# A change to a kernel

A Trainium2 kernel in Tile. Each change is traced through the code before it is run; then its result is given, and at the end why.

## The inputs

From the reference program:

~~~python
D_MODEL = 1024
BATCH = 1
SEQ = 1024
DEPTH = 2
CHUNK = 64
N_A_LAYERS = DEPTH // 2
N_B_LAYERS = DEPTH - N_A_LAYERS
A_HEADS = 8
A_HEAD_K = 128
A_HEAD_V = 128
A_QK_WIDTH = A_HEADS * A_HEAD_K
A_V_WIDTH = A_HEADS * A_HEAD_V
A_CONV = 4
A_CONV_WIDTH = 2 * A_QK_WIDTH + A_V_WIDTH
A_IN_WIDTH = 2 * A_QK_WIDTH + 2 * A_V_WIDTH + 2 * A_HEADS
B_HEADS = 16
B_HEAD_DIM = 64
B_WIDTH = B_HEADS * B_HEAD_DIM
LEFT_CHUNKS = 8
BAND = (LEFT_CHUNKS + 1) * CHUNK
REL_CLIP = 256
FFN_DIM = 2816
FFN_CONV = 3
EPS = 1e-6
NEG_INF = -1e30
kernel_name = "yoco_gdn_chunkattn_convffn"
_drawn_inputs = setup_inputs
def setup_inputs(seed: int = 0) -> dict:
    key = jax.random.key(seed)
    ks = jax.random.split(key, 22)
    def nrm(k, shape, scale):
        return jax.random.normal(k, shape, jnp.float32) * scale
    dt = jnp.exp(jax.random.uniform(ks[5], (N_A_LAYERS, A_HEADS), jnp.float32,
                                    minval=math.log(1e-3), maxval=math.log(1e-1)))
    return {
        "x": nrm(ks[0], (BATCH, SEQ, D_MODEL), 1.0),
        "a_norm": 1.0 + nrm(ks[1], (N_A_LAYERS, D_MODEL), 0.02),
        "a_w_in": nrm(ks[2], (N_A_LAYERS, D_MODEL, A_IN_WIDTH), D_MODEL ** -0.5),
        "a_conv": nrm(ks[3], (N_A_LAYERS, A_CONV, A_CONV_WIDTH), A_CONV ** -0.5),
        "a_A_log": jnp.log(jax.random.uniform(ks[4], (N_A_LAYERS, A_HEADS), jnp.float32, minval=1.0, maxval=16.0)),
        "a_dt_bias": dt + jnp.log(-jnp.expm1(-dt)),
        "a_out_norm": 1.0 + nrm(ks[6], (N_A_LAYERS, A_HEAD_V), 0.02),
        "a_w_out": nrm(ks[7], (N_A_LAYERS, A_V_WIDTH, D_MODEL), A_V_WIDTH ** -0.5),
        "kv_norm": 1.0 + nrm(ks[8], (D_MODEL,), 0.02),
        "w_kv": nrm(ks[9], (D_MODEL, 2 * B_WIDTH), D_MODEL ** -0.5),
        "b_norm": 1.0 + nrm(ks[10], (N_B_LAYERS, D_MODEL), 0.02),
        "b_w_q": nrm(ks[11], (N_B_LAYERS, D_MODEL, B_WIDTH), D_MODEL ** -0.5),
        "b_rel_bias": nrm(ks[12], (N_B_LAYERS, B_HEADS, 2 * REL_CLIP + 1), 0.1),
        "b_w_out": nrm(ks[13], (N_B_LAYERS, B_WIDTH, D_MODEL), B_WIDTH ** -0.5),
        "f_norm": 1.0 + nrm(ks[14], (DEPTH, D_MODEL), 0.02),
        "f_w_up": nrm(ks[15], (DEPTH, D_MODEL, 2 * FFN_DIM), D_MODEL ** -0.5),
        "f_conv": nrm(ks[16], (DEPTH, FFN_CONV, 2 * FFN_DIM), FFN_CONV ** -0.5),
        "f_conv_b": nrm(ks[17], (DEPTH, 2 * FFN_DIM), 0.01),
        "f_w_down": nrm(ks[18], (DEPTH, FFN_DIM, D_MODEL), FFN_DIM ** -0.5),
        "final_norm": 1.0 + nrm(ks[19], (D_MODEL,), 0.02),
    }
def setup_inputs(seed=0):
    import zlib
    import numpy as np
    out = dict(_drawn_inputs(seed))
    spreads = {}
    factors = {'a_out_norm': 4.458,
     'kv_norm': 8.0,
     'b_norm': 8.0,
     'b_rel_bias': 7.741,
     'f_norm': 2.961,
     'f_conv_b': 6.054,
     'final_norm': 2.838}
    for name, (base, spread) in spreads.items():
        noise = np.random.default_rng([zlib.crc32(name.encode()), seed]).standard_normal(out[name].shape)
        drawn = base * np.exp(spread * noise) if base else spread * noise
        out[name] = __import__('jax').numpy.asarray(drawn.astype(out[name].dtype))
    for name, factor in factors.items():
        out[name] = (out[name] * factor).astype(out[name].dtype)
    return out
~~~

## The kernel

This version passes the check below. Parts that the changes do not touch are left out, as marked.

~~~python
from collections import deque
from contextlib import ExitStack
import concourse.bass as bass
import concourse.tile as tile
from concourse import mybir
from concourse.masks import make_identity
from concourse._compat import with_exitstack
F32 = mybir.dt.float32
F32R = mybir.dt.float32r
I32 = mybir.dt.int32
AF = mybir.ActivationFunctionType
ALU = mybir.AluOpType
AX = mybir.AxisListType
P = 128
SEQ = 1024
KT = 8
HALF = 512
# ... lines 18 to 38 left out
):
    nc = tc.nc
    SB = dict(reuse_waits="tile")
    PS = dict(space=bass.MemoryType.PSUM, reuse_waits="tile")
# ... lines 43 to 57 left out
    g_f = take(16).rearrange("p (l k) -> p l k", l=2)
# ... lines 59 to 79 left out
    def split_w(raw, shape, fold=None, on_act=False):
        n = 4 if fold is not None and not on_act else min(env.get("cut", 1), shape[1])
        cut = [slice(i * shape[1] // n, (i + 1) * shape[1] // n) for i in range(n)]
        if on_act:
            for k in range(shape[1]):
                nc.scalar.activation(raw[:, k], raw[:, k], AF.Copy, scale=fold[:, k : k + 1])
        elif fold is not None:
            f = fold.rearrange("p (k o) -> p k o", o=1).broadcast_to(shape)
            for c in cut:
                nc.gpsimd.tensor_tensor(raw[:, c], raw[:, c], f[:, c], op=ALU.mult)
        hi = wp.tile(shape, F32R, name="whi", tag="whi")
        lo = wp.tile(shape, F32R, name="wlo", tag="wlo")
        nc.scalar.copy(hi, raw)
        for c in cut:
            nc.gpsimd.tensor_tensor(lo[:, c], raw[:, c], hi[:, c].bitcast(F32), op=ALU.subtract)
        return hi, lo
    def load_w(src, c0, k0=0, nk=KT, w=P, fold=None, on_act=False):
        shape = [P, nk, w]
        raw = wp.tile(shape, F32, name="wraw", tag="wraw", bufs=2)
        nc.sync.dma_start(out=raw, in_=src[k0 * P : (k0 + nk) * P, c0 : c0 + w].rearrange("(k p) m -> p k m", p=P))
        return split_w(raw, shape, fold, on_act)
# ... lines 101 to 174 left out
    class Flow(Weave):
        def __init__(self):
            super().__init__()
            self.T, self.free, self.aux = 0.0, dict(D=0.0, A=0.0, G=0.0), deque([[0.0], [0.0]])
# ... lines 179 to 186 left out
        def add(self, rank, lock, cond, gen, ready=None):
            self.items.append([rank, lock, cond, gen, ready])
            self.items.sort(key=lambda it: it[0])
        def pe(self, n, dt=0.22):
            self.T += n * dt
        def on(self, e, cost, after=0.0):
            self.sums = getattr(self, "sums", {}); self.sums[e] = self.sums.get(e, 0) + cost + .05
# ... lines 194 to 205 left out
        def bank(self):
            while self.aux[0][0] > self.T:
                yield min(self.aux[0][0], self.T + 1.0)
            self.aux.popleft()
            self.aux.append([1e9])
            return self.aux[-1]
# ... lines 212 to 250 left out
        def run(self, done):
            while not done():
                some = None
                held = set()
                for it in self.items:
                    rank, lock, cond, gen, ready = it
# ... lines 257 to 259 left out
                    if ready is None:
                        it[4] = ready = cond()
                    if ready is not None and ready + self.slack <= self.T and not self.full(rank):
                        some = it
# ... lines 264 to 282 left out
    def dense_gen(load, post):
        wt = load()
        for s in range(2):
            ps = pacc.tile([P, HALF], F32, name="acc", tag="acc", bufs=3)
# ... lines 287 to 290 left out
    def split_act(dst, src, s, k):
        nc.scalar.copy(dst[0][k][s], src)
        (nc.vector if k % 2 == 0 else nc.gpsimd).tensor_tensor(dst[1][k][s], src, dst[0][k][s].bitcast(F32), op=ALU.subtract)
# ... lines 294 to 296 left out
    env = {"acc": sum_in_acts}
    hp = wp = None
    def norm_steps(h, s, g, dst, keep=False, gap=False):
        run = env["run"](s) if "run" in env else None
        acc = run if run is not None else env["acc"](s)
        before = None
        for k in range(KT):
            sq = acc if k == 0 else env["tmp"]()
            nc.scalar.activation(sq, h[k][:, hs(s)], AF.Square)
            if before is not None:
                nc.vector.tensor_tensor(acc, acc, before, op=ALU.add)
            before = sq if k > 0 else None
            yield
        if run is not None:
            acc = env["acc"](s)
            nc.vector.tensor_tensor(acc, run, before, op=ALU.add)
            yield
        else:
            nc.vector.tensor_tensor(acc, acc, before, op=ALU.add)
            if gap:
                yield
        pss = env["aux"]("pss")
        for t in range(4):
            mm(pss[:, 2 * t : 2 * t + 2], acc[:, t * P : (t + 1) * P], ones[:, 0:2], start=True, stop=True)
        rs = rsn[:, s]
        nc.scalar.activation(rs, pss[:, 0:8], AF.Sqrt, scale=1.0 / SEQ, bias=epst)
        nc.vector.reciprocal(rs, rs)
# ... lines 324 to 330 stand in the diff
            mm(psb[:, t * P : (t + 1) * P], rs[:, 2 * t : 2 * t + 1].broadcast_to([P, P]), ident, start=True, stop=True)
        before = None
        for k in range(KT):
            t_ = h[k][:, hs(s)] if keep else env["tmp"]()
            if g is None:
                nc.vector.tensor_tensor(t_, psb[:, 0:HALF], h[k][:, hs(s)], op=ALU.mult)
            else:
                nc.vector.scalar_tensor_tensor(t_, h[k][:, hs(s)], g[:, k : k + 1], psb[:, 0:HALF], op0=ALU.mult, op1=ALU.mult)
            nc.scalar.copy(dst[0][k][s], t_)
            if before is not None:
                low(*before)
            before = t_, k
            yield
        low(*before)
    wv = None
    def queue_out(w, h, n, soon, d_r, residual, early, start_need, late_need, g, alloc, begin, begin_need, both, delay):
# ... lines 347 to 355 left out
        def go_on():
            begin()
# ... lines 358 to 362 left out
        def sums(jobs):
# ... lines 364 to 378 left out
        def first_parts():
            a, b = [load_w(w, m * P, nk=n) for m in range(2)]
            yield from sums([(a, 0, 0), (a, 0, 1), (b, 1, 0)])
            yield from sums([(b, 1, 1)])
        def part(m, halves):
            wt = load_w(w, m * P, nk=n)
            for s in halves:
                yield from sums([(wt, m, s)])
        def rest(s):
            w_ = 1024 // (KT - n)
            it = norm_steps(h, s, g, normed, keep=True)
            for c in range(KT - n):
                wt = load_w(w, c * w_, k0=n, nk=KT - n, w=w_)
                for m in range(c * w_ // P, (c + 1) * w_ // P):
# ... lines 393 to 397 left out
                    next(it)
            if s == 1:
                tails.append(it)
                return
            def go():
                t0 = wv.now
                next(it)
                yield
                wv.late.append((lambda: True, lambda: t0 + 3, it))
# ... lines 407 to 409 left out
        acts, normed = [[[[None, None] for _ in range(KT)] for _ in range(2)] for _ in range(2)]
# ... lines 411 to 420 left out
        return acts, normed, tails
    main_ps = ctx.enter_context(ExitStack())
    pacc = main_ps.enter_context(tc.tile_pool(name="pacc", bufs=3, **PS))
    pchain = main_ps.enter_context(tc.tile_pool(name="pchain", bufs=2, **PS))
    paux = main_ps.enter_context(tc.tile_pool(name="paux", bufs=2, **PS))
    pone = main_ps.enter_context(tc.tile_pool(name="pone", bufs=1, **PS))
# ... lines 427 to 434 left out
    with ExitStack() as ph:
        wp = ph.enter_context(tc.tile_pool(name="wp0", bufs=2, **SB))
        dp = ph.enter_context(tc.tile_pool(name="dp", bufs=1, **SB))
# ... lines 438 to 472 left out
        tiles = [0, 0]
        def units(s, wt, post):
            ps = pacc.tile([P, HALF], F32, name="acc", tag="acc", bufs=3)
# ... lines 476 to 485 left out
        def raw_tile(c0):
            raw = wp.tile([P, KT, P], F32, name="wraw", tag="wraw", bufs=2)
            nc.sync.dma_start(out=raw, in_=a_w_in[:, c0 : c0 + P].rearrange("(k p) m -> p k m", p=P))
            return raw
        def split_tile(raw):
            wt = split_w(raw, [P, KT, P])
            wv.on("G", 2.75, wv.on("A", 1.0))
            return wt
        def dense_tile(c0, post):
            raw = raw_tile(c0)
            yield
            wt = split_tile(raw)
# ... lines 498 to 631 left out
            at = dp.tile([P, 4, P], F32, name="at", tag="at", bufs=4)
# ... lines 633 to 705 left out
        def merge(t, j):
# ... lines 707 to 727 left out
            nc.scalar.copy(X, pm[:, :, 0:32])
# ... lines 729 to 744 left out
            for i in (1, 3):
                nc.scalar.copy(X[b[i]], pm[b[i], :, 0:32])
# ... lines 747 to 827 left out
        def finish(t, j):
# ... lines 829 to 833 left out
            for hd, vv in zip(hds, vvs):
# ... lines 835 to 846 left out
            for hd, vv in zip(hds, vvs):
# ... lines 848 to 851 left out
            for hd, vv in zip(hds, vvs):
# ... lines 853 to 915 left out
        def split_yt(yt, s, k):
            nc.scalar.copy(acts[0][k][s], yt)
# ... lines 918 to 923 left out
        def gate_z(hd):
            def post(s, ps):
                zt = dp.tile([P, HALF], F32, name="zt", tag="zt", bufs=3)
                nc.scalar.copy(zt, ps)
# ... lines 928 to 951 left out
        def load_gates():
            raw = dp.tile([P, KT, 16], F32, name="raw16", tag="at", bufs=4)
            w16 = dp.tile([P, KT, 32], F32R, name="w16", tag="ke", bufs=4)
            nc.sync.dma_start(out=raw, in_=a_w_in[:, 4096:4112].rearrange("(k p) m -> p k m", p=P))
            nc.scalar.copy(w16[:, :, 0:16], raw)
            nc.gpsimd.tensor_tensor(w16[:, :, 16:32], raw, w16[:, :, 0:16].bitcast(F32), op=ALU.subtract)
            gT = [dq.tile([32, HALF], F32, name="gT", tag="mn", bufs=8) for _ in range(2)]
            return w16, gT
        def project_gates(w16, gT, s):
            ps = pacc.tile([P, HALF], F32, name="accg", tag="acc", bufs=3)
# ... lines 962 to 964 left out
            nc.scalar.copy(gT[s], ps[0:32])
        def gates(gT):
# ... lines 967 to 969 left out
            nc.scalar.copy(ba, psg[:, :, 0:16])
# ... lines 971 to 989 left out
            nc.scalar.copy(gc.rearrange("p a c j -> p (a c j)"), psc[:, 0:128])
# ... lines 991 to 993 left out
            nc.scalar.copy(gr, pst[0:64, 0:128])
# ... lines 995 to 1005 left out
        def begin_input():
# ... lines 1007 to 1015 left out
            for s in range(2):
# ... lines 1017 to 1019 left out
                it = turn_x(s)
                for _ in range(3):
                    next(it)
                for n, (wt, post) in enumerate(zip(wts, posts)):
                    ps = pacc.tile([P, HALF], F32, name="acc", tag="acc", bufs=3)
                    for i in range(KT):
                        dense(ps, wt, 0, xh, xl, FULL[i : i + 1], s, first=i == 0, last=i == KT - 1)
                        next(it, None)
# ... lines 1028 to 1051 left out
        env["tmp"] = lambda: dp.tile([P, HALF], F32, name="sq", tag="zt", bufs=3)
        env["run"] = lambda s: late.tile([P, HALF], F32, name="run", tag="run", bufs=1)
        env["aux"] = lambda name: pone.tile([P, HALF], F32, name=name, tag="pm")
        h, late = [], None
        def begin():
            nonlocal hp, late
            early_dp.close()
            late = ph.enter_context(tc.tile_pool(name="late", bufs=1, **SB))
            hp = ctx_h.enter_context(tc.tile_pool(name="hp", bufs=1, side="right", **SB))
            h.extend(hp.tile([P, SEQ], F32, name=f"h1_{k}", tag=f"h1_{k}") for k in range(KT))
            wv.mark("begun")
            return
            yield
# ... lines 1065 to 1073 left out
        its = {}
        def out_tile(m, s):
            shape = [P, KT, P]
            raw = wp.tile(shape, F32, name="wraw", tag="wraw", bufs=2)
            nc.sync.dma_start(out=raw, in_=a_w_out[:, m * P : (m + 1) * P].rearrange("(k p) m -> p k m", p=P))
# ... lines 1079 to 1081 left out
            wt = split_tile(raw)
            yield 1
            ps = pacc.tile([P, HALF], F32, name="acco", tag="acc", bufs=3)
# ... lines 1085 to 1092 left out
            def then():
                nc.scalar.dma_start(out=quarter(d_r0, m, s), in_=h[m][:, hs(s)])
                if m == 0:
                    its[s] = norm_steps(h, s, g_f[:, 0], normed, keep=True)
                next(its[s])
                wv.on("D", 0.75, wv.on("A", 0.65))
                if m == KT - 1:
                    next(its[s])
                    t0 = wv.on("D", 0.65)
                    if s == 1:
                        tails.append(its[s])
                    else:
                        wv.add(1, "normed", lambda: t0 + 0.5, tail(its[s]))
            wv.later(wv.on("D", 0.7), then)
            yield
        def tail(it):
            for _ in it:
                yield wv.T + 1.2
        env["cut"] = 4
        ORDER = [(w[0], int(w[1])) for w in "k0 k1 k2 k3 q0 q1 k4 q2 q3 k5 v0 v1 k6 v2 v3 k7 q4 q5 q6 q7 v4 v5 v6 v7".split()]
# ... lines 1113 to 1129 left out
        with tc.manual_schedule(engines={mybir.EngineType.PE, mybir.EngineType.DVE, mybir.EngineType.Activation}):
            tails = []
            acts, normed = [[[[None, None] for _ in range(KT)] for _ in range(2)] for _ in range(2)]
# ... lines 1133 to 1148 left out
            wv.add(0, "begin", wv.when(*[(w, hd, 1) for w in ("prep", "merged") for hd in range(4, 8)]), begin())
# ... lines 1150 to 1158 left out
            env["cut"] = 1
            del env["run"]
    def two_tiles(wts, tail):
        pss = [[pacc.tile([P, HALF], F32, name="acc", tag="u", bufs=4) for _ in range(2)] for _ in wts]
        for s in range(2):
            for n, (ps, wt) in enumerate(zip(pss, wts)):
# ... lines 1165 to 1171 left out
    def ffn(layer, h, hp, xs, tail, d_r, last):
        w_up, w_dn = f_w_up[layer], f_w_down[layer]
        sub, add = ALU.subtract, ALU.add
        tt = lambda eng, o, a, b, op: eng.tensor_tensor(o, a, b, op=op)
        d_c = d_r if layer == 0 else {(c, s, u): dram.tile([P, SEQ], F32, name=f"d_c{c}{s}{u}") for c in range(2) for s in range(2) for u in range(2)}
        d_e = [dram.tile([P, SEQ], F32, name=f"d_e{layer}_{u}") for u in range(2)]
        left, right = ExitStack(), ExitStack()
        tp = left.enter_context(tc.tile_pool(name=f"ft{layer}", bufs=1, **SB))
        wf = right.enter_context(tc.tile_pool(name=f"fw{layer}", bufs=1, side="right", **SB))
        wd = right.enter_context(tc.tile_pool(name=f"fd{layer}", bufs=1, side="right", **SB))
        ctx_x = ExitStack()
        xt = ctx_x.enter_context(tc.tile_pool(name=f"xt{layer}", bufs=1, **SB))
        NG = 9
        RINGS = dict(u=3, d=2, e=2)
        seq, jobs = [], {}
        def at(i, f, rank=1):
            jobs.setdefault(max(i, 0), []).append((rank, f))
        def cut_high(src, ring, copy=nc.scalar.copy):
            hi, lo = [(wd if ring == "e" else wf).tile([P, HALF], F32R, name=ring + x, tag=ring + x, bufs=RINGS[ring]) for x in "hl"]
            copy(hi, src)
            return hi, lo
        def cut_low(src, hi, lo, eng):
            tt(eng, lo, src, hi.bitcast(F32), sub)
        def cut(src, ring, copy=nc.scalar.copy):
            hi, lo = cut_high(src, ring, copy)
            cut_low(src, hi, lo, nc.gpsimd)
            return hi, lo
# ... lines 1199 to 1203 left out
        lo4, hi4 = range(4), range(4, 8)
        own = lambda ks, s: [(xs[0][k][s], xs[1][k][s]) for k in ks]
        more = lambda n: [tuple(xt.tile([P, HALF], F32R, name=f"x{n}{i}{k}", tag=f"x{n}{i}{k}") for i in "hl") for k in range(4)]
        X = {1: own(lo4, 0), 2: own(hi4, 0)}
        b = lambda k, s: h[k][:, hs(s)]
        def sums(n):
            for k in range(4):
# ... lines 1211 to 1217 stand in the diff
                    tt(nc.vector, b(4 + k, 0), b(4 + k, 0), b(k, 0), sub)
        place = {7: lambda k: b(k, 1), 6: lambda k: b(k, 0), 5: lambda k: b(4 + k, 1), 4: lambda k: b(4 + k, 0)}
        def highs(n):
            if n == 7:
                X[7] = [tuple(actp.tile([P, HALF], F32R, name=f"x7{i}{k}", tag=f"x{i}{k}_1") for i in "hl") for k in range(4)]
            for k in range(4):
                nc.scalar.copy(X[n][k][0], place[n](k))
        def lows(n):
            for k in range(4):
                tt(nc.vector, X[n][k][1], place[n](k), X[n][k][0].bitcast(F32), sub)
        raw, ops = {}, {}
        def room(j, q):
            tag = {(2, 12): "dh", (1, 21): "a21", (1, 22): "a22"}.get((j, q), f"r{q}")
            return (wd if tag[0] == "a" else wf).tile([P, 4, P], F32, name=f"r{q}", tag=tag, bufs=1 if tag == "r12" or tag[0] == "a" else 2)
# ... lines 1232 to 1238 stand in the diff
            a = lambda q: raw[j, q]
            if (j, n) in summed:
                return
            summed.add((j, n))
            if n == 7:
                tt(nc.vector, a(21), a(11), a(21), sub)
            elif n == 6:
                tt(nc.vector, a(21), a(22), a(21), sub)
            elif n == 5:
                tt(nc.vector, a(11), a(21), a(11), add)
            elif n == 3:
                tt(nc.vector, a(12), a(12), a(21), sub)
        def operand(j, n, lo=True):
# ... lines 1252 to 1258 stand in the diff
        pre, conv_t, hid, keep, bank = {}, {}, {}, {}, {}
        def new_pre(j, v):
            if (j, v) not in pre:
                pre[j, v] = tp.tile([P, SEQ], F32, name="gv"[v] + "pre", tag="gv"[v] + "pre")
            return pre[j, v]
        def taps(j, v, step, c0=0, c1=SEQ):
            w, m = cf[:, layer, FP * v + j, :], FP * v + j
            if (j, v) not in conv_t:
                if v == 0:
                    conv_t[j, v] = tp.tile([P, SEQ], F32, name="gate", tag="gate")
                else:
                    conv_t[j, v] = hp.tile([P, SEQ], F32, name="val", tag=f"h{layer + 1}_{j % 4}")
            t_, p_ = conv_t[j, v], pre[j, v]
            if step == 0:
                nc.scalar.activation(t_[:, c0:c1], p_[:, c0:c1], AF.Identity, scale=w[:, 2:3], bias=cfb[:, layer, m : m + 1])
            else:
                a = max(c0, step)
                nc.vector.scalar_tensor_tensor(t_[:, a:c1], p_[:, a - step : c1 - step], w[:, 2 - step : 3 - step], t_[:, a:c1], op0=ALU.mult, op1=ALU.add)
        def silu(j, c0=0, c1=SEQ):
            nc.scalar.activation(conv_t[j, 0][:, c0:c1], conv_t[j, 0][:, c0:c1], AF.Silu)
        def gated(j, c0=0, c1=SEQ):
            tt(nc.vector, conv_t[j, 1][:, c0:c1], conv_t[j, 1][:, c0:c1], conv_t[j, 0][:, c0:c1], ALU.mult)
        def hidden(j, c0=0, c1=SEQ):
            if j not in hid:
                if j == FP - 1:
                    hid[j] = [fin.tile([P, SEQ], F32R, name=f"hid{i}", tag=f"hid{i}") for i in "hl"]
                else:
                    room_ = {18: (5, 6), 19: (7, 2), 20: (3, 4)}[j]
                    hid[j] = [hp.tile([P, SEQ], F32R, name=f"hid{i}", tag=f"h{layer + 1}_{n}") for n, i in zip(room_, "hl")]
            (hh, hl), v_ = hid[j], conv_t[j, 1]
            nc.scalar.copy(hh[:, c0:c1], v_[:, c0:c1])
            tt(nc.vector, hl[:, c0:c1], v_[:, c0:c1], hh[:, c0:c1].bitcast(F32), sub)
        def product(j, n):
            o = {2: 1, 4: 7, 3: 5}.get(n, n)
            if n == 1 and j < 3:
                bank[j, n] = pacc.tile([P, SEQ], F32, name="pu1", tag="d", bufs=2)[:, 0:HALF]
            elif o == n:
                bank[j, n] = pacc.tile([P, HALF], F32, name=f"pu{n}", tag="u", bufs=4)
            for k in range(4):
                triple(bank[j, o], ops[j, n], X[n][k], kc[k], o == n and k == 0, k == 3)
        def after(j, n):
            p_ = bank[j, {2: 1, 4: 7, 3: 5}.get(n, n)]
            if n == 1:
                keep[j] = tp.tile([P, HALF], F32, name="keep", tag="keep", bufs=2)
                nc.scalar.copy(keep[j], p_)
            elif n == 6:
                tt(nc.vector, keep[j], p_, keep[j], add)
                keep[j, 7] = tp.tile([P, HALF], F32, name="keep7", tag="keep7")
                tt(nc.vector, keep[j, 7], bank[j, 7], keep[j], add)
            elif n == 5:
                tt(nc.vector, new_pre(j, 1)[:, HALF:SEQ], p_, keep[j, 7], add)
            elif n == 2:
                nc.scalar.copy(new_pre(j, 0)[:, 0:HALF], p_)
            elif n == 4:
                tt(nc.vector, new_pre(j, 1)[:, 0:HALF], p_, keep[j], add)
            elif n == 3:
                tt(nc.vector, new_pre(j, 0)[:, HALF:SEQ], p_, keep[j], add)
        pos = {}
        ORDER = 1, 2, 5, 3, 6, 7, 4
        def step(key, f):
            pos[key] = len(seq)
# ... lines 1320 to 1328 stand in the diff
                    X[3] = own(hi4, 1)
# ... lines 1330 to 1347 stand in the diff
            for g in range(NG):
                for n, o in zip(ORDER, (2, 3, 5, 6, 8, 9, 11) if g == 0 else (-2, 0, 2, 4, 6, 8, 10)):
                    if c == 7 * (2 * g + 1) + 6 + o:
                        step(("d", g, n), lambda g=g, n=n: second(g, n))
        end, fin_at = pos[FP - 1, 7], pos["d", NG - 1, 4]
        early = pos["p", 1, 3]
        for i, (j, n) in due.items():
# ... lines 1355 to 1357 left out
                at(i - 2, lambda low=low: low[0](), 2.5)
            else:
                at(i - 2, lambda j=j, n=n: operand(j, n), 1)
                if j > 3 and n in (6, 4):
                    at(i - 2, lambda j=j, n=n: left_sum(j, n - 1), 1.05)
            if n != 2 or j > 2:
                at(i + 1, lambda j=j, n=n: after(j, n), 0)
# ... lines 1365 to 1385 stand in the diff
            at(i, lambda q=q: load(*q), 3)
        for j in range(3, FP - 1):
            for q, s in ((21, 2), (11, 3), (22, 4), (12, 7)):
                at(pos[j, s], lambda j=j, q=q: load(j + 1, q), 3)
        v0, v1, v2, g0, g1, g2 = [(v, i) for v in (1, 0) for i in range(3)]
        when = {
            0: [(11, (g0,), 0), (12, (v0,), 0), (13, (v1,), 2), (13, (v2,), 2.7), (15, (g1, g2, silu), 2), (17, (gated,), 2)],
# ... lines 1393 to 1410 left out
        def open_fin():
            nonlocal fin
            ctx_x.close()
            fin = right.enter_context(tc.tile_pool(name=f"fin{layer}", bufs=1, side="right", **SB))
# ... lines 1415 to 1423 left out
        def weights(g, n, other=lambda: None):
            a = lambda q: araw[g, q]
            if n == 5:
                araw[g, 0] = wd.tile([P, HALF], F32, name="ay", tag="ay", bufs=1)
                tt(nc.vector, a(0), a(21), a(22), add)
            elif n == 3:
                tt(nc.vector, a(0), a(0), a(11), sub)
                tt(nc.vector, a(12), a(12), a(0), sub)
                other()
            elif n == 7:
                tt(nc.vector, a(21), a(11), a(21), sub)
            aops[g, n] = cut(a({1: 11, 2: 12, 5: 0, 3: 12, 6: 0, 7: 21, 4: 22}[n]), "d")
        def channels(g, n):
            b11, b12, b21, b22 = [conv_t[2 * g + k, 1][:, hs(s)] for k in range(2) for s in range(2)]
            if n == 5:
                tt(nc.vector, b11, b12, b11, sub)
            elif n == 6:
                tt(nc.vector, b11, b22, b11, sub)
            elif n == 7:
                tt(nc.vector, b12, b22, b12, sub)
            elif n == 4:
                tt(nc.vector, b21, b21, b11, sub)
            src = {1: b11, 2: b21, 5: b11, 3: b22, 6: b11, 7: b12, 4: b21}[n]
            bops[g, n] = cut_high(src, "e")
            if n != 3:
                cut_low(src, *bops[g, n], nc.gpsimd if n in (6, 7) else nc.vector)
            return lambda: cut_low(src, *bops[g, n], nc.vector)
        def second(g, n):
            new = n in (1, 5, 6)
            if new:
                banks[g] = [pacc.tile([P, SEQ], F32, name="pd", tag="d", bufs=2) for _ in range(2)]
            w_, x_ = (aops[g, n], bops[g, n]) if layer == 0 else (bops[g, n], aops[g, n])
            for f in range(4):
                triple(banks[g][f // 2][:, hs(f % 2)], w_, x_, kc[f], new, True)
        def drain(g, n):
            for u in range(2):
                ps = banks[g][u]
                if n in (6, 7):
                    t_ = stage[g, n, u] = stage[g, 3 if n == 6 else 5, u]
                    tt(nc.vector, t_, ps, t_, add)
                else:
                    t_ = stage[g, n, u] = hp.tile([P, SEQ], F32, name="stage", tag=f"h{layer + 1}_{4 + u + (0 if n in (1, 5) else 2)}")
                    nc.scalar.copy(t_, ps)
# ... lines 1467 to 1472 left out
        def send(g, n):
            for u in range(2):
                if g == 0 and (layer == 1 or n == 1):
                    nc.sync.dma_start(out=total(n, u), in_=stage[g, n, u])
                else:
                    nc.gpsimd.dma_start(out=total(n, u), in_=stage[g, n, u], accum_op=add)
        def load_e(u):
            stage["e", u] = hp.tile([P, SEQ], F32, name="stage", tag=f"h{layer + 1}_{(3, 4)[u]}")
            nc.sync.dma_start(out=stage["e", u], in_=d_e[u])
        def send_e(u, n):
            nc.gpsimd.dma_start(out=total(n, u), in_=stage["e", u], accum_op=add)
# ... lines 1484 to 1504 left out
        k0 = 2 * NG
        fw, fh, fps, norms = {}, {}, {}, []
        n0 = len(seq)
        slots = [(k, 1) for k in range(4)] + [(k, 1) for k in range(4, 8)] if layer == 0 else [(k, 0) for k in range(4)] + [(k, 1) for k in range(4)]
        last_at = [pos[FP - 1, s] for s in (3, 4, 5, 6)] + [end + 1] * 4
        if layer == 1:
# ... lines 1511 to 1513 left out
        def load_last(q):
            tag = ("a11", "a12", "r11", "r21", "r22", "r11", "r22", "r21")[q]
            wp_, bufs = (wd, 1) if tag[0] == "a" else (wf, 2)
            if layer == 0:
                t_ = wp_.tile([P, 4, P], F32, name="fr", tag=tag, bufs=bufs)
                nc.sync.dma_start(out=t_, in_=w_dn[k0 * P :, q * P : (q + 1) * P].rearrange("(k p) m -> p k m", p=P))
                t_ = t_.rearrange("p k m -> p (k m)")
            else:
                k, c = q // 2, q % 2
                t_ = wp_.tile([P, HALF], F32, name="fr", tag=tag, bufs=bufs)
                nc.sync.dma_start(out=t_, in_=w_dn[(k0 + k) * P : (k0 + k + 1) * P, hs(c)])
            fw[q] = t_
        def cut_last(q):
            k, s = slots[q]
            hi, lo = [actp.tile([P, HALF], F32R, name=f"f{x}{q}", tag=f"x{x}{k}_{s}") for x in "hl"]
            nc.scalar.copy(hi, fw[q])
# ... lines 1530 to 1535 left out
        if layer == 0:
            def part(s, m, ks):
                def f():
                    if ks[0] == 0:
                        if s == 0 and m > 3:
                            if m % 2 == 0:
                                fps["d"] = pacc.tile([P, SEQ], F32, name="pf", tag="d", bufs=2)
                            fps[s, m] = fps["d"][:, hs(m % 2)]
                        else:
                            fps[s, m] = pacc.tile([P, HALF], F32, name="pf", tag="u", bufs=4)
                    for k in ks:
                        triple(fps[s, m], fw[m], [t_[:, hs(s)] for t_ in hid[k0 + k]], kc[k], k == 0, k == 3)
# ... lines 1548 to 1550 left out
            def closing(s, m):
                def f():
                    tt(nc.vector, fh[m][:, hs(s)], fps[s, m], fh[m][:, hs(s)], add)
                    nc.sync.dma_start(out=d_h[m][:, hs(s)], in_=fh[m][:, hs(s)])
                    if m == 0:
                        norms.append(norm_steps(fh, s, None, last))
# ... lines 1557 to 1561 left out
            for m in range(KT):
                step(("f", 0, m, 0), part(0, m, range(3)))
            for m in range(KT):
                step(("f", 0, m), part(0, m, range(3, 4)))
            for m in range(KT):
                step(("f", 1, m), part(1, m, range(4)))
# ... lines 1568 to 1570 left out
            def fin_h():
# ... lines 1572 to 1577 left out
                def tmp():
                    rooms.append(rooms.pop(0))
                    return wf.tile([P, HALF], F32, name="nt", tag=rooms[-1], bufs=3)
                env["tmp"] = tmp
                env["acc"] = lambda s: wf.tile([P, HALF], F32, name="nacc", tag="dh", bufs=2)
                env["aux"] = lambda name: pacc.tile([P, SEQ], F32, name=name, tag="d", bufs=2)
            at(end, fin_h, 3)
        else:
# ... lines 1586 to 1599 left out
            def tile_of(t, ks):
                def f():
                    if ks[0] == 0:
                        if t in (0, 1, 4, 5):
                            ps = pacc.tile([P, SEQ], F32, name="pf", tag="d", bufs=2)
                            fps[t] = [ps[:, hs(c)] for c in range(2)]
                        else:
                            fps[t] = [pacc.tile([P, HALF], F32, name="pf", tag="u", bufs=4) for _ in range(2)]
                    for c in range(2):
# ... lines 1609 to 1611 left out
                        for k in ks:
                            hh, hl = [x_[:, t * P : (t + 1) * P] for x_ in hid[k0 + k]]
# ... lines 1614 to 1618 left out
            its = {}
            def closing(t):
                def f():
                    its[t] = last(t, fh[t], fin)
                    for c in range(2):
                        tt(nc.vector, fh[t][:, hs(c)], fps[t][c], fh[t][:, hs(c)], add)
                        if t == KT - 1:
                            if c == 0:
                                next(its[t - 1], None)
                            next(its[t])
                    if t < KT - 1:
                        next(its[t])
                        if t > 0:
                            next(its[t - 1], None)
                    else:
                        next(its[t], None)
                return f
            for t in range(4):
                step(("f", t, 0), tile_of(t, range(3)))
            for t in range(4):
                step(("f", t), tile_of(t, range(3, 4)))
            for t in range(4, KT):
                step(("f", t), tile_of(t, range(4)))
# ... lines 1642 to 1646 left out
        with tc.manual_schedule():
            for i in range(len(seq) + 8):
                for _, f in sorted(jobs.pop(i, ()), key=lambda j_: j_[0]):
# ... lines 1650 to 1657 left out
    pacc = main_ps.enter_context(tc.tile_pool(name="pacc1", bufs=1, **PS))
    env["aux"] = lambda name: pacc.tile([P, SEQ], F32, name=name, tag="d", bufs=2)
    d_h = [dram.tile([P, SEQ], F32, name=f"d_h{k}") for k in range(KT)]
    xb = ([[None, None] for _ in range(KT)], [[None, None] for _ in range(KT)])
    ctx_f, tail0 = ffn(0, h, hp, normed, tails[0], d_r0, xb)
    ctx_o = ctx.enter_context(ExitStack())
    wp = ctx_o.enter_context(tc.tile_pool(name="wp1", bufs=2, **SB))
# ... lines 1665 to 1670 left out
    with ExitStack() as ph:
        odd = ctx_o.enter_context(tc.tile_pool(name="bp1", bufs=1, **SB))
        bp = ph.enter_context(tc.tile_pool(name="bp", bufs=1, **SB))
        for _ in range(3):
            bp.tile([P, HALF], F32, name="vt", tag="vt", bufs=3)
        early_bp = ExitStack()
        even = early_bp.enter_context(tc.tile_pool(name="bp0", bufs=1, side="right", **SB))
        kvs = {}
        lows = {}
        def q_low(i):
            if i not in lows:
                lows[i] = [(odd if i else even).tile([P, SEQ], F32R, name=f"qL{a}", tag=f"qL{a}", bufs=1) for a in range(2)]
                for a in range(2):
                    nc.gpsimd.memset(lows[i][a][64 - 64 * a : 128 - 64 * a].bitcast(F32), 0.0)
            return lows[i]
        wv = Flow()
        def kv_tile(src, c0, g, post):
            shape = [P, KT, P]
            raw = wp.tile(shape, F32, name="wraw", tag="wraw", bufs=2)
            nc.sync.dma_start(out=raw, in_=src[:, c0 : c0 + P].rearrange("(k p) m -> p k m", p=P))
            yield
            wt = split_w(raw, shape, fold=g)
            wv.on("G", 2.75, wv.on("A", 1.0, wv.on("G", 2.6)))
            yield
            for s in range(2):
                ps = pacc.tile([P, HALF], F32, name="acc", tag="acc", bufs=3)
# ... lines 1697 to 1702 left out
        def queue_kv(p):
            own = [(slice(64 * a, 64 * a + 64), slice(64 - 64 * a, 128 - 64 * a)) for a in range(2)]
            kv = kvs[p] = {}
            def post_k(s, ps):
# ... lines 1707 to 1709 left out
                for a, (r, r2) in enumerate(own):
                    nc.scalar.copy(kA[a][r, c], ps[r])
# ... lines 1712 to 1732 left out
            def turn(s, vt):
# ... lines 1734 to 1739 left out
                for vs, src in views:
                    nc.scalar.copy(vs[:, :, 0:64], src)
                slot[0] = 1e9
                def low():
                    for vs, src in views:
                        nc.vector.tensor_tensor(vs[:, :, 64:128], src, vs[:, :, 0:64].bitcast(F32), op=ALU.subtract)
# ... lines 1746 to 1748 left out
            def post_v(s, ps):
# ... lines 1750 to 1752 left out
                nc.scalar.copy(vt, ps)
# ... lines 1754 to 1758 left out
            if p == 0:
                pss = next(first)
                for post, ps in zip((post_k, post_q), pss):
                    for s in range(2):
                        post(s, ps[s])
            for n, (src, c0, g, post) in enumerate(((w_kv, p * P, g_kv, post_k), (b_w_q, p * P, g_b, post_q), (w_kv, 1024 + p * P, g_kv, post_v))):
                if p > 0 or n == 2:
                    free = [] if p < 2 else [(("scored", "o")[n == 2], p - 2)]
                    wv.dense.append((lambda: True, there(*free), kv_tile(src, c0, g, post)))
# ... lines 1768 to 1770 left out
        def bias_tile(hd):
            b = bp.tile([P, 640], F32, name="bt", tag="bt", bufs=3)
            src = bass.AP(b_bias.tensor, b_bias.offset + hd * 767, [[1, P], [1, 640]])
            nc.sync.dma_start(out=b, in_=src)
# ... lines 1775 to 1777 left out
        live, sc_free, po_free, pts, shares = [0], [0.0], [0.0], deque(), deque()
# ... lines 1779 to 1789 left out
        def score(u, kv, a, t, bt):
# ... lines 1791 to 1795 left out
            k0 = (t - nk + 1) * P
            qs = slice(t * P, (t + 1) * P)
            kA, qA, qL = kv["k"], kv["q"], kv["ql"]
            for i in range(n):
                c = slice(k0 + i * w, k0 + (i + 1) * w)
# ... lines 1801 to 1838 left out
        def turn_run():
            for p, a, tp in units:
# ... lines 1841 to 1845 left out
                for b0 in range(0, len(blocks), 2):
# ... lines 1847 to 1866 left out
                    for s_, h_, l_ in v:
                        nc.scalar.copy(h_, s_)
# ... lines 1869 to 1877 left out
        def apply_run():
            left = sum(1 for _ in units)
            po = None
            while left:
# ... lines 1882 to 1886 left out
                if b0 == 0:
# ... lines 1888 to 1890 left out
                    po = pacc.tile([P, HALF], F32, name="poT", tag="po", bufs=1)
# ... lines 1892 to 1899 left out
                if ends:
                    left -= 1
                    tm = bp.tile([64, 256], F32, name="tm", tag="tm", bufs=2)
                    nc.scalar.copy(tm, po[0:64, 0:256])
# ... lines 1904 to 1929 left out
        env["tmp"] = spare
        env["aux"] = lambda name: pB.tile([P, HALF], F32, name=name, tag="pt", bufs=2)
        env["acc"] = sum_in_acts
        def early_o(k, s):
# ... lines 1934 to 1937 left out
            nc.scalar.copy(acts[0][k][s], yt)
# ... lines 1939 to 1944 left out
        acts, normed = [[[[None, None] for _ in range(KT)] for _ in range(2)] for _ in range(2)]
        def begin():
            nonlocal hp
            early_bp.close()
            hp = ctx_h.enter_context(tc.tile_pool(name="hp2", bufs=1, side="right", **SB))
            h.extend(hp.tile([P, SEQ], F32, name=f"h2_{k}", tag=f"h2_{k}") for k in range(KT))
            wv.mark("begun")
            return
            yield
        NO = 6
        def part_raw(m):
            raw = wp.tile([P, NO, P], F32, name="wraw", tag="wraw", bufs=2)
            nc.sync.dma_start(out=raw, in_=b_w_out[0 : NO * P, m * P : (m + 1) * P].rearrange("(k p) m -> p k m", p=P))
            return raw
        def part_split(raw):
            wt = split_w(raw, [P, NO, P])
# ... lines 1961 to 1971 left out
        def first_parts():
# ... lines 1973 to 1983 left out
            for n, (m, s, k) in enumerate(order):
# ... lines 1985 to 1989 left out
                if k == 0:
                    banks[m, s] = pacc.tile([P, HALF], F32, name="acco", tag="acc", bufs=3)
# ... lines 1992 to 1995 left out
        def part_units(wt, m, s):
            ps = pacc.tile([P, HALF], F32, name="acco", tag="acc", bufs=3)
# ... lines 1998 to 2003 left out
        def part(m, halves):
            raw = part_raw(m)
            load_h(m)
            yield
            wt = part_split(raw)
# ... lines 2009 to 2011 left out
        its = {}
        def rest(s):
# ... lines 2014 to 2023 left out
            for m in range(KT):
                c = m * P // w_
                ps = pacc.tile([P, HALF], F32, name="acco", tag="acc", bufs=3)
                for k in range(NO, KT):
                    dense(ps, wts[c], m * P - c * w_, *acts, [(k - NO, k)], s, first=k == NO, last=k == KT - 1)
                    if k < KT - 1:
                        yield
                if m == 0:
                    wts.append(split_w(raws[1], shape))
                    wv.on("G", 2.7, wv.on("A", 1.0))
                nc.vector.tensor_tensor(h[m][:, hs(s)], ps, h[m][:, hs(s)], op=ALU.add)
# ... lines 2035 to 2041 stand in the diff
                        if s == 1:
                            tails.append(its[s])
                        else:
                            wv.add(1, "normed", lambda t0=wv.T: t0 + 1.5, tail(its[s]))
                wv.later(wv.on("D", 0.7), then)
# ... lines 2047 to 2052 stand in the diff
        main_ps.close()
        pB = ph.enter_context(tc.tile_pool(name="pB", bufs=1, **PS))
        pacc = ph.enter_context(tc.tile_pool(name="paccB", bufs=1, **PS))
        env["cut"] = 4
        with tc.manual_schedule():
            for p in range(1, 8):
                queue_kv(p)
            wv.add(1, "score", lambda: 0.0, score_run())
# ... lines 2061 to 2064 left out
            wv.add(0, "begin", wv.when(("o", 6), ("act", 6, 0), ("act", 6, 1)), begin())
# ... lines 2066 to 2074 left out
        env["cut"] = 1
    ctx_o.close()
    pacc = ctx.enter_context(tc.tile_pool(name="pacc2", bufs=1, **PS))
    env["aux"] = lambda name: pacc.tile([P, SEQ], F32, name=name, tag="d", bufs=2)
# ... lines 2079 to 2103 left out
    ctx_f, _ = ffn(1, h, hp, normed, tails[0], d_r1, norm_out)
# ... lines 2105 to 2155 left out
~~~

## The check

Each version is built for the chip and then run in the instruction-level simulator with its race detector on. The run must end, and the outputs must be finite and agree with the reference within bounds. A version can fail by a data race, a semaphore race, a deadlock, NaN or inf, wrong values, a read of memory that it has not written, or a refusal by the build. The simulator fills memory that was never written with NaN and refuses most reads of bytes that still belong to an earlier tile. Tile gives a tile its slot at its first write; tiles of one tag take their slots in the order in which the code first writes them, while other ready work may be reordered; a deadlock over slots is found when the kernel is built.

## Change 1, to the kernel above

~~~diff
--- before.py
+++ after.py
@@ -324,7 +324,7 @@
         yield
         act_tiles((s,), dst)
         def low(t_, k):
-            eng = (nc.gpsimd if k < 4 else nc.vector) if keep and s == 1 else (nc.vector if k % 2 == 0 else nc.gpsimd)
+            eng = (nc.gpsimd if k in (0, 2, 4, 6) else nc.vector) if keep and s == 1 else (nc.vector if k % 2 == 0 else nc.gpsimd)
             eng.tensor_tensor(dst[1][k][s], t_, dst[0][k][s].bitcast(F32), op=ALU.subtract)
         psb = env["aux"]("psb")
         for t in range(4):
@@ -1211,7 +1211,7 @@
                 if n == 7:
                     tt(nc.vector, b(k, 1), b(4 + k, 1), b(k, 1), sub)
                 elif n == 6:
-                    tt(nc.vector, b(k, 0), b(k, 1), b(k, 0), add)
+                    nc.gpsimd.dma_start(out=b(k, 0), in_=b(k, 1), accum_op=add)
                 elif n == 5:
                     tt(nc.vector, b(4 + k, 1), b(4 + k, 1), b(k, 0), sub)
                 else:
@@ -1232,7 +1232,7 @@
         def load(j, q, t_=None):
             t_ = t_ or room(j, q)
             k0, m = 4 * (q % 10 - 1), j if q < 20 else FP + j
-            (nc.gpsimd if j + layer == 0 else nc.sync).dma_start(out=t_, in_=w_up[k0 * P : (k0 + 4) * P, m * P : (m + 1) * P].rearrange("(k p) m -> p k m", p=P))
+            nc.sync.dma_start(out=t_, in_=w_up[k0 * P : (k0 + 4) * P, m * P : (m + 1) * P].rearrange("(k p) m -> p k m", p=P))
             raw[j, q] = t_.rearrange("p k m -> p (k m)")
         summed = set()
         def left_sum(j, n):
@@ -1252,7 +1252,7 @@
             a = lambda q: raw[j, q]
             left_sum(j, n)
             src = a({1: 11, 2: 12, 7: 21, 6: 21, 5: 11, 4: 22, 3: 12}[n])
-            ops[j, n] = cut_high(src, "u")
+            ops[j, n] = cut_high(src, "e" if n == 1 and j < 3 else "u")
             if lo:
                 cut_low(src, *ops[j, n], nc.gpsimd)
             return lambda: cut_low(src, *ops[j, n], nc.vector)
@@ -1320,9 +1320,11 @@
             seq.append(f)
         ops0 = {}
         first_ps = {}
+        if layer == 0:
+            pacc.tile([P, SEQ], F32, name="pu1", tag="d", bufs=2)
         def plain(i):
             def f():
-                s, r, c = ((0, 0, 0), (0, 0, 1), (0, 1, 0), (0, 1, 1), (1, 0, 0), (1, 1, 0), (1, 0, 1), (1, 1, 1))[i]
+                s, r, c = ((0, 0, 0), (0, 1, 0), (0, 0, 1), (0, 1, 1), (1, 0, 0), (1, 1, 0), (1, 0, 1), (1, 1, 1))[i]
                 if c == 0:
                     first_ps[s, r] = pacc.tile([P, HALF], F32, name="pu0", tag="u", bufs=4)
                 if i == 4:
@@ -1330,18 +1332,25 @@
                 x_ = own((lo4, hi4)[c], s)
                 for k in range(4):
                     triple(first_ps[s, r], ops0[r, c], x_[k], kc[k], c == 0 and k == 0, c == 1 and k == 3)
-                    if (i, k) == ((0, 3), (1, 3))[layer]:
+                    if (i, k) in ([(1, 0)], [(1, 3), (2, 3)])[layer]:
                         next(tail)
-                    if (i, k) == ((1, 1), (2, 2))[layer]:
+                    if (i, k) == ((3, 0), (3, 2))[layer]:
+                        aux = env["aux"]
+                        env["aux"] = lambda name: pacc.tile([P, HALF], F32, name=name, tag="u", bufs=4)
                         for _ in tail:
                             pass
+                        env["aux"] = aux
             return f
-        for i in range(8):
-            step((0, i), plain(i))
+        def begin(r):
+            for i in r:
+                step((0, i), plain(i))
+        begin(range(4))
         first = [(1, 1), (2, 1), (1, 2), (2, 2), (1, 7), (1, 6), (1, 5), (2, 7), (1, 4), (1, 3), (2, 6), (2, 5), (2, 4), (3, 1), (2, 3)]
         plan = first + [(j, n) for j in range(3, FP) for n in (1, 7, 6, 5, 2, 4, 3) if (j, n) != (3, 1)]
         due = {}
         for c, (j, n) in enumerate(plan):
+            if c == 2:
+                begin(range(4, 8))
             pos[c // 7 + 1, c % 7 + 1] = pos["p", j, n] = len(seq)
             due[len(seq)] = (j, n)
             step((j, -n), lambda j=j, n=n: product(j, n))
@@ -1365,21 +1374,20 @@
         def nx(j, s):
             return pos[j + 1, s] if j + 1 < FP else end + s
         late = [room(1, q) for q in (21, 22)]
-        for q in (11, 12, 21, 22):
+        for q in (11, 21, 12, 22):
             load(0, q)
         load(1, 11)
         for q, t_ in zip((21, 22), late):
             load(1, q, t_)
         def cut0(r, c):
-            ops0[r, c] = cut(raw[0, 10 * (r + 1) + c + 1], "d" if (r, c) == (1, 1) else "u", nc.gpsimd.tensor_copy if r == 0 else nc.scalar.copy)
-        cut0(0, 0)
-        at(0, lambda: [cut0(0, 1), cut0(1, 0), cut0(1, 1)], 0)
-        for i, (s, r) in ((2, (0, 0)), (4, (0, 1)), (7, (1, 0)), (8, (1, 1))):
+            ops0[r, c] = cut(raw[0, 10 * (r + 1) + c + 1], "d" if (r, c) == (1, 1) else "u", nc.gpsimd.tensor_copy if c == 0 else nc.scalar.copy)
+        at(0, lambda: [cut0(0, 0), cut0(1, 0), [None for _ in env.pop("x7", ())]], -1)
+        at(0, lambda: [cut0(0, 1), cut0(1, 1)], 0)
+        for i, (s, r) in zip((3, 4, 9, 10), ((0, 0), (0, 1), (1, 0), (1, 1))):
             at(i, lambda s=s, r=r: nc.scalar.copy(new_pre(0, r)[:, hs(s)], first_ps[s, r]), 0)
         X[6], X[5], X[4] = more("t2"), more("t1"), more("t4")
         for i, f, n, r in (
-            (5, sums, 7, 1), (6, highs, 7, 1.5), (6, sums, 6, 2), (6, highs, 6, 2), (7, lows, 7, 2), (8, lows, 6, 2),
-            (9, sums, 5, 2), (9, highs, 5, 2), (10, lows, 5, 2), (11, sums, 4, 2), (11, highs, 4, 2), (12, lows, 4, 2),
+            (7,sums,7,1),(8,sums,6,2),(8,highs,7,1.5),(9,lows,7,2),(10,highs,6,1.5),(10,lows,6,2),(11,sums,5,2),(11,highs,5,2),(12,lows,5,2),(13,sums,4,2),(13,highs,4,2),(14,lows,4,2),
         ):
             at(i, lambda f=f, n=n: f(n), r)
         for i, q in ((0, (2, 11)), (0, (1, 12)), (1, (2, 12)), (6, (2, 21)), (7, (2, 22)), (14, (3, 11)), (16, (3, 21)), (17, (3, 22)), (18, (3, 12))):
@@ -2035,7 +2043,7 @@
                 def then(s=s, m=m):
                     nc.scalar.dma_start(out=quarter(d_r1, m, s), in_=h[m][:, hs(s)])
                     if m == 0:
-                        its[s] = norm_steps(h, s, g_f[:, 1], normed, keep=True, gap=s == 0)
+                        its[s] = norm_steps(h, s, g_f[:, 1], normed, keep=True, gap=True)
                     next(its[s])
                     wv.on("D", 0.75, wv.on("A", 0.65))
                     if m == KT - 1:
@@ -2047,6 +2055,9 @@
                 yield
         def tail(it):
             for n, _ in enumerate(it):
+                if n == KT + 1:
+                    env["x7"] = it
+                    return
                 yield wv.T + (0.8, 2.2)[n] if n < 2 else wv.T + 1.1
         queue_kv(0)
         wv.auto = False
~~~

### Trace

1. The hunks, in diff order.
- `low`: with `keep and s == 1`, even k goes to GpSimd and odd k to Vector.
- `sums(6)`: four Vector adds become four GpSimd accumulate DMAs, SBUF to SBUF, on `h[k]`, k = 0..3.
- `load`: every load now goes on `nc.sync`.
- `operand`: (1,1) and (2,1) take ring "e" (pool `wd`, 2 slots) instead of "u".
- A `pu1` tile, tag "d", is named and not written in layer 0.
- `plain`: new (s,r,c) order, new tail points, and `psb` from PSUM tag "u".
- The first eight steps are split 4 + 2 products + 4.
- `cut0` moves to job 0, the `first_ps` copies move, and the `sums`/`highs`/`lows` table shifts about two jobs later.
- `gap=True` for both halves, and `tail` stops at n == 9, leaving the rest in `env["x7"]`.

2. Positions by hand. Steps 0..3 are plain 0..3, step 4 is (1,1), step 5 is (2,1), steps 6..9 are plain 4..7. For c = 2 to 9 the position is c + 8: (1,2) 10, (2,2) 11, (1,7) 12, (1,6) 13, (1,5) 14, (2,7) 15, (1,4) 16, (1,3) 17. These equal the old positions, so only c = 0 and 1 moved.

3. `low` in the s = 1 tail: both engines read SBUF `t_` and write an SBUF tile, and no operand is in PSUM. Each k is written once. Legal and ordered by tile dependencies.

4. Accumulate DMA: `out=b(k, 0), in_=b(k, 1), accum_op=add`. The Trainium skill's DMA page ties accumulate to GpSimd and warns that another write of the same bytes in flight is lost. The last writer of `b(k,0)` before this DMA is the norm. `sums(7)` at job 7 writes `b(k,1)` first, `highs(6)` reads at job 10, `sums(5)` at 11. Tile waits on the DMA's completion for each. All operands are F32, so no cast, and the sum is the same. It closes.

5. Loads on sync: `raw[0,q]` has tags r11, r21, r12, r22. `load(2, 11)` is the third r11 tile, at job 0 rank 3, after `cut0(0,0)` at rank -1. `load(1, 12)` reuses the one r12 slot after `cut0(0,1)` at rank 0. It closes.

6. Rings. u holds ops0 (0,0), (1,0), (0,1); d holds (1,1). Operand (1,2) at job 8 takes the slot of (0,0), last read at step 6. Operand (2,2) at job 9 takes (1,0), last read at step 7. Operand (1,7) at job 10 takes (0,1), last read at step 8. Ring e holds (1,1) and (2,1), read at steps 4 and 5, long before the `channels` of g = 0. It closes.

7. PSUM. Tag u: `first_ps[0,0]`, `first_ps[0,1]`, `psb`, `first_ps[1,0]`, then `first_ps[1,1]` at step 7 reuses the first, freed by the copy at job 3. Tag d: `pss`, `bank[1,1]`, `bank[2,1]`; the third waits on `pss`, read by the Sqrt. The unwritten `pu1` tile takes no slot, since a slot is given at a first write. `psb[:, 0:HALF]` fits one bank.

8. Tail counts. Layer 0: eight yields plus the `run` yield are consumed earlier, so one `next` at (1,0) does `pss` and the loop finishes at (3,0). Layer 1: eight are consumed, then gap at (1,3), `pss` at (2,3), the rest at (3,2). Half s = 1 is first read at step 6. For s = 0 in layer 1, n = 0 is gap, n = 1 is `pss`, n = 2..9 are k = 0..7. So n = 9 leaves only `low` of k = 7, run at job 0 rank -1, before plain 2 reads it. It closes.

9. `first_ps` copies: jobs 3, 4, 9, 10 follow the c = 1 steps 2, 3, 8, 9. `pre[0,0]` is full at job 9 and `pre[0,1]` at job 10, before g0 at 11 and v0 at 12. `highs(7)` at job 8 reuses the tags `x{i}{k}_1`, last read at steps 6 and 7. It closes.

10. Does the shifted table outlive the `h` slots? `taps(0, 1, 0)` makes `val` with `tag=f"h{layer + 1}_{j % 4}"`, that is `h1_0` in layer 0, the single slot of `h[0]`. The schedule entry is `(12, (v0,), 0)`, unchanged. Before, `sums(4)` ran at job 11, and it is the last reader of `h[0]`: `tt(nc.vector, b(4 + k, 0), b(4 + k, 0), b(k, 0), sub)`. Now it is `(13,sums,4,2)`. So the Activation write of v0 at job 12 needs a slot that is freed only by a Vector instruction traced in job 13.

11. Is that a cycle or only a stall? Activation is FIFO and stands at v0. Vector must get through the rest of job 12 and job 13 up to `sums(4)`. `lows(5)` in job 12 needs `highs(5)` of job 11, already issued. `left_sum(1,5)` needs no Activation result later than v0. At job 13, v1 has rank 2 like `sums(4)`; the sort is stable and the table precedes `when`, so v1 follows if entries are registered in printed order.

12. The remaining Vector item of job 12 is `at(i - 2, lambda low=low: low[0](), 2.5)`. If it covers (1,5), i = 14, then in job 12 Vector runs `cut_low` at rank 2.5, which needs `cut_high` of rank 1 on Activation, queued behind v0. The chain closes: v0 waits for `sums(4)`, `sums(4)` waits behind `cut_low`, `cut_low` waits for `cut_high`, `cut_high` waits behind v0. The condition stands in left-out lines 1355 to 1357. Only the line `early = pos["p", 1, 3]`, equal to 17, just above the loop, hints that the steps before 17 are singled out.

13. Correction to a possible reading of step 10: the old tile stays valid until its release, so the late read of `h[0]` gives no stale data. The fault is waiting, not wrong values. Layer 1 has the same pattern with `h2_0`.

14. Weighing. Rings, PSUM, tails and the accumulate DMA hold. The one inversion is v0 at job 12 against `sums(4)` at job 13 on a one-slot tag. It is certain as an inversion, and becomes a deadlock over slots at build if the early lows run on Vector, which the printed lines suggest but do not settle. The forecast is a deadlock, with a stall that still passes as the alternative.

Verdict before the run: it deadlocks (chance of passing: 40 in 100).

### Result

The version deadlocked.

~~~text
DeadlockException: Deadlock detected!
Tile r11_7947 (needed by I-7948, InstDMACopy from kernel.py::1235) is waiting for a slot of tag 'r11' (without tag= or offset=, a tile's tag is its name) of pool 'fw0' (bufs=2); all of that tag's slots are held by r11_7548, r11_7594.
Tile val_7884 (needed by I-7885, InstActivation from kernel.py::1273) is waiting for a slot of tag 'h1_0' of pool 'hp' (bufs=1); all of that tag's slots are held by h1_0_6528.
If the tiles on a line above must be live at the same time, raise bufs= for their tag or give some of them another tag.
  line 2163, in kernel: with _tile.TileContext(nc) as tc:
~~~

## Trying a fix

Steps 10 to 12 found it: `val_7884` is v0's tile, `h1_0_6528` is `h[0]`, and `(13,sums,4,2)` releases it too late. `r11_7947`, likely `load(3, 11)`, is queued behind the same stall. `sums(4)` must precede v0; job 11 also covers `h2_0`.

~~~diff
--- before.py
+++ after.py
@@ -1388,5 +1388,5 @@
         X[6], X[5], X[4] = more("t2"), more("t1"), more("t4")
         for i, f, n, r in (
-            (7,sums,7,1),(8,sums,6,2),(8,highs,7,1.5),(9,lows,7,2),(10,highs,6,1.5),(10,lows,6,2),(11,sums,5,2),(11,highs,5,2),(12,lows,5,2),(13,sums,4,2),(13,highs,4,2),(14,lows,4,2),
+            (7,sums,7,1),(8,sums,6,2),(8,highs,7,1.5),(9,lows,7,2),(10,highs,6,1.5),(10,lows,6,2),(11,sums,5,2),(11,highs,5,2),(11,sums,4,2),(12,lows,5,2),(13,highs,4,2),(14,lows,4,2),
         ):
             at(i, lambda f=f, n=n: f(n), r)
~~~

In job 11 `sums(4)` follows `sums(6)` and `sums(5)`, and its result still waits for `highs(4)` in job 13. Every printed read of `h[0]` then precedes v0 in job 12, so its slot and the `r11` queue drain. The table keeps its other places. The remaining risk is a fault hidden until now, in the accumulate DMA, the moved norm tail or left-out lines; passing is more likely than not. Chance of passing: 77 in 100.

The patched version passed the check.

The run confirms that `sums(4)` in job 11, ahead of v0, removes the deadlock; the patched version was not run on a chip. The patch cures the fault. It gives up only the two-job shift of `sums(4)`, while `highs(4)` keeps job 13. The link of `r11_7947` to `load(3, 11)` was a guess from the order of the loads. No other hunk was tested alone.

## Why change 1 failed

By the rule on slots given with the check, tiles of one tag are first written in code order, so a first write waits for the last use of the tile that holds the slot. If that last use is traced later and waits, even indirectly, for work that `tc.manual_schedule()` keeps behind the write on the write's engine, the wait never ends and the build refuses. Before the change `(11, sums, 4, 2)` put the last read of `h[0]` one job ahead of `(12, (v0,), 0)`.

On a chip. The build stops while the instructions are being ordered, so no program exists and nothing reaches a chip.

The trace in hindsight. Step 10 decided it, and step 12 gave the likely path that turns the inversion into a cycle. Recounted: (1,5) is at position 14, so its operand is in job 12, and the u ring, the tag "u" banks and the tail counts hold as written.

Step 12 rested on left-out lines for the Vector `cut_low`; the message fits that path but does not print it. Step 11 assumed registration order for v1. The failing run settles step 14's doubt between stall and deadlock, though the `r11` wait was not foreseen. The patched version builds with both layers, so the layer 1 pattern of step 13 does not stop it either; whether layer 1 alone would have stopped the failing version was not run.

To carry over. When a table of jobs is shifted later, compare the last use of each tile with the first write that takes over its slot, whichever of the two moved. If the write now comes first in the code, follow each engine's order for a cycle.
